# A change to a kernel

A Trainium2 kernel in Tile for eight cores. Each change is traced through the code before it is run; then its result is given, and at the end why.

## The inputs

From the reference program:

~~~python
D_MODEL = 2048
BATCH = 1
SEQ = 256
DEPTH = 1
A_HEADS = 8
A_HEAD_DIM = 128
A_WIDTH = A_HEADS * A_HEAD_DIM
MOBA_BLOCK = 256
MOBA_TOPK = 3
MOBA_Q_CHUNK = 16
ROPE_THETA = 500000.0
ROPE_DIM = A_HEAD_DIM // 4
R_HEADS = 8
R_KEY_DIM = 128
R_VAL_DIM = 128
R_KWIDTH = R_HEADS * R_KEY_DIM
R_VWIDTH = R_HEADS * R_VAL_DIM
R_CHUNK = 64
N_BRANCH = 2
D_FF = 4 * D_MODEL
D_IN = 3 * A_WIDTH + 2 * R_KWIDTH + 2 * R_VWIDTH + N_BRANCH * D_MODEL
EPS = 1e-6
kernel_name = "hybrid_moba_hgrn2_gated_merge_block"
_drawn_inputs = setup_float32
def setup_float32(seed: int = 0) -> dict:
    key = jax.random.key(0)
    ks = jax.random.split(key, 16)
    f32 = jnp.float32
    def nrm(k, shape, fan_in):
        return jax.random.normal(k, shape, f32) * (fan_in ** -0.5)
    def gain(k, shape):
        return 1.0 + 0.02 * jax.random.normal(k, shape, f32)
    return {
        "x": jax.random.normal(ks[0], (BATCH, SEQ, D_MODEL), f32),
        "w_in": nrm(ks[1], (DEPTH, D_MODEL, D_IN), D_MODEL),
        "b_gate": 0.02 * jax.random.normal(ks[2], (DEPTH, N_BRANCH, D_MODEL), f32),
        "attn_norm_g": gain(ks[3], (DEPTH, D_MODEL)),
        "q_norm_g": gain(ks[4], (DEPTH, A_HEAD_DIM)),
        "k_norm_g": gain(ks[5], (DEPTH, A_HEAD_DIM)),
        "hgrn_lb_logits": 0.5 * jax.random.normal(ks[6], (DEPTH + 1, R_KWIDTH), f32),
        "hgrn_out_norm_g": gain(ks[7], (DEPTH, R_VAL_DIM)),
        "w_up_a": nrm(ks[8], (DEPTH, A_WIDTH, D_MODEL), A_WIDTH),
        "w_up_r": nrm(ks[9], (DEPTH, R_VWIDTH, D_MODEL), R_VWIDTH),
        "w_out": nrm(ks[10], (DEPTH, D_MODEL, D_MODEL), D_MODEL),
        "mlp_norm_g": gain(ks[11], (DEPTH, D_MODEL)),
        "w_mlp1": nrm(ks[12], (DEPTH, D_MODEL, D_FF), D_MODEL),
        "w_mlp2": nrm(ks[13], (DEPTH, D_FF, D_MODEL), D_FF),
    }
def setup_float32(seed=0):
    import zlib
    import numpy as np
    out = dict(_drawn_inputs(seed))
    spreads = {}
    factors = {'b_gate': 8.0,
     'attn_norm_g': 7.369,
     'q_norm_g': 8.0,
     'k_norm_g': 8.0,
     'hgrn_lb_logits': 2.976,
     'hgrn_out_norm_g': 31.956,
     'mlp_norm_g': 9.127}
    for name, (base, spread) in spreads.items():
        noise = np.random.default_rng([zlib.crc32(name.encode()), seed]).standard_normal(out[name].shape)
        drawn = base * np.exp(spread * noise) if base else spread * noise
        out[name] = jnp.asarray(drawn.astype(out[name].dtype))
    for name, factor in factors.items():
        out[name] = (out[name] * factor).astype(out[name].dtype)
    return out
def setup_inputs():
    return {k: jnp.asarray(v).astype(jnp.bfloat16) for k, v in setup_float32(0).items()}
~~~

## The kernel

This version passes the check below. Parts that the changes do not touch are left out, as marked.

~~~python
import numpy as np
import concourse.bass as bass
from concourse import mybir
from concourse.libnrt import PhysicalAddress, logical_to_physical_core_id
from concourse.replica_groups import get_dma_mask_from_physical
BF = mybir.dt.bfloat16
F32 = mybir.dt.float32
U8 = mybir.dt.uint8
ACT = mybir.ActivationFunctionType
ALU = mybir.AluOpType
AX = mybir.AxisListType
EPS = 1e-6
CORES = ("core_a", "core_b", "hbm")
def input_shard_spec():
    return {
        "w_up_a": (None, None, CORES),
        "w_up_r": (None, None, CORES),
        "w_out": (None, None, CORES),
        "w_mlp1": (None, None, CORES),
        "b_gate": (None, None, CORES),
# ... lines 21 to 26 stand in the diff
    ang = pos[:, None] * inv[None, :]
    cos = np.cos(ang).astype(np.float32).reshape(2, 128, 16)
    sin = np.sin(ang).astype(np.float32).reshape(2, 128, 16)
    rope = np.concatenate([cos, cos, -sin, sin], axis=2).transpose(1, 0, 2)
# ... lines 31 to 38 left out
def _after(tc, later, first):
    tc.add_manual_dep(
        later.ins, first.ins.name,
        mybir.DependencyInfo(mybir.DependencyClass.Sync, mybir.DependencyReason.DATA),
        reason="a load issued behind an exchange",
    )
def kernel(tc, ins, outs):
    nc = tc.nc
    out = outs[0]
    V, S, G, T = nc.vector, nc.scalar, nc.gpsimd, nc.tensor
# ... lines 49 to 51 left out
    steps = []
    def at(place):
        def add(fn):
# ... lines 55 to 65 stand in the diff
         tc.sbuf_pool(name="cst", bufs=1) as cst, \
         tc.sbuf_pool(name="wts", bufs=1) as wts, \
         tc.sbuf_pool(name="act", bufs=1) as act, \
# ... lines 69 to 71 left out
        def sb(name, shape, dt=BF, pool=None, **kw):
            return (pool or act).tile(shape, dt, name=name, **kw)
        def mm_bank(name, shape):
            return pmm.tile(shape, F32, name=name, tag="mm")
        def sm_bank(name, shape, dt=F32):
            return psm.tile(shape, dt, name=name, tag="sm")
        e1 = [sb(f"e1_{b}", [128, 256]) for b in range(2)]
        r1 = [sb(f"r1_{b}", [128, 8, 256]) for b in range(2)]
        e2 = [sb(f"e2_{h}", [128, 2, 128]) for h in range(2)]
        r2 = [sb(f"r2_{h}", [128, 8, 2, 128]) for h in range(2)]
        e3 = [sb(f"e3_{h}", [128, 2, 128]) for h in range(2)]
# ... lines 83 to 96 stand in the diff
                for arm in tc.SwitchCoreId([mybir.EngineType.Pool], n=128):
                    even = arm.logical - arm.logical % 2
                    n = 0
                    for head in range(2):
# ... lines 101 to 103 left out
                        cc.remote_dma(dst[:, arm.logical % 2], src[:, head], remote_sem=sem_of[id(dst)],
                                      pid=to.pnc, routing_id=to.rid, dma_engine_mask=mask)
                cc.wait_inc(sem_of[id(dst)], n, acquire=[dst[:]])
            def gather(dst, src, pat="R p a t -> S p R a t"):
                n = cc.remote_dma_broadcast_einops(dst[:], src[:], remote_sem=sem_of[id(dst)], repeat=pat)
                cc.wait_inc(sem_of[id(dst)], n, acquire=[dst[:]])
# ... lines 110 to 113 left out
            nc.scalar.dma_start(out=vec[0:16, :], in_=ins["attn_norm_g"][0, :].rearrange("(k p) -> k p", p=128))
# ... lines 115 to 118 left out
            pid = nc.sync.partition_id()
            ident = sb("ident", [128, 128], pool=cst)
# ... lines 121 to 142 left out
            G.affine_select(out=causal[:], in_=causal[:], compare_op=ALU.is_ge, fill=-1e30, base=0, pattern=[[-1, 128]], channel_multiplier=1)
            def rsqrt(dst, src, mult, n):
                G.tensor_scalar(dst, src, mult, EPS, ALU.mult, ALU.add)
                G.tensor_tensor(dst, dst, mhalf[:, 0:n], ALU.pow)
            win = ins["w_in"]
            par = pid % 2
            def load_in(dst, col, width, a=0, n=16):
                return nc.sync.dma_start(out=dst[:, a:a + n, :], in_=win[0, a * 128:(a + n) * 128, bass.ds(pid * width + col, width)].rearrange("(k p) c -> p k c", p=128))
            def load_pair(dst, even_col, odd_col, a):
                c = pid * 128 + even_col + par * (odd_col - 128 - even_col)
                return nc.sync.dma_start(out=dst[:, a * 8:a * 8 + 8, :], in_=win[0, a * 1024:(a + 1) * 1024, bass.ds(c, 256)].rearrange("(k p) c -> p k c", p=128))
            def load_k(dst, src, a, n=8):
                return nc.sync.dma_start(out=dst[:, a * n:a * n + n, :], in_=src[a * n * 128:(a + 1) * n * 128, :].rearrange("(k p) c -> p k c", p=128))
            wA = sb("wA", [128, 16, 256], pool=wts, tag="w8_0")
            wB = sb("wB", [128, 16, 256], pool=wts, tag="w8_1")
            wC = sb("wC", [128, 16, 256], pool=wts, tag="wig")
            wG = sb("wG", [128, 16, 128], pool=wts)
            wg = [sb(f"wg{b}", [128, 16, 256], pool=wts, tag=f"w8_{2 + b}") for b in range(2)]
            for a in range(2):
# ... lines 162 to 175 stand in the diff
                    T.matmul(pwm[:], warm[:, 0:128], warm[:], start=True, stop=True)
            at(9.1)(_)
            banks = {}
            col = sb("col", [128, 32], F32, pool=cst)
            @at(12.3)
            def _():
                pv = sm_bank("pv", [128, 16], BF)
                T.transpose(pv[:], vec[0:16, :], ident[0:16, 0:16])
                V.tensor_copy(col[:, 0:16], pv[:])
            hT = sb("hT", [128, 16, 256])
            ss = sb("ss", [128, 2, 2], F32)
            rs = sb("rs", [128, 2], F32)
# ... lines 188 to 191 left out
            def turn(c, h):
# ... lines 193 to 195 left out
                pu = pmm.tile([128, 8 - m, 128], BF, name="pt2", tag="mm")
# ... lines 197 to 205 left out
            def _():
                for h in range(2):
                    S.activation(junk[h], x[h][:, 0:1024], ACT.Square, accum_out=ss[:, h, 0:1])
            dg = sb("dg", [128, 2, 128], F32, tag="tgt10")
            @at(16.5)
            def _():
                S.activation(junk[2], x[0][:, 1024:2048], ACT.Square, accum_out=ss[:, 0, 1:2])
                V.scalar_tensor_tensor(junk[3], x[1][:, 1024:2048], 1.0, x[1][:, 1024:2048], ALU.mult, ALU.mult, accum_out=ss[:, 1, 1:2])
                G.tensor_tensor(rs[:], ss[:, :, 0], ss[:, :, 1], ALU.add)
                rsqrt(rs[:], rs[:], 1.0 / 2048, 2)
            @at(19.0)
            def _():
                for h in range(2):
                    V.tensor_scalar(dg[:, h, :], identf[:], rs[:, h:h + 1], None, ALU.mult)
                G.tensor_scalar(rsh[:], rs[:], 0.5, 0.0, ALU.mult, ALU.add)
# ... lines 221 to 227 stand in the diff
                    T.matmul(prb[:, h, :], ones_f[:], dg[:, h, :], start=True, stop=True)
                S.copy(RB[:], prb[:].rearrange("p h t -> p (h t)"))
# ... lines 230 to 244 stand in the diff
                S.activation(lb[:, 3:4], lb[:, 3:4], ACT.Tanh, scale=0.5)
                V.tensor_scalar(hb[:], col[:, 16:20], 0.5, None, ALU.mult)
# ... lines 247 to 258 stand in the diff
                V.tensor_copy(mg[:], pv3[:])
            def proj_calls(w, c0, ps, t0=0, n=256, ks=range(16)):
                return [((lambda k=k: (ps(), w[:, k, c0:c0 + 128], hT[:, k, t0:t0 + n])), dict(start=(k == 0), stop=(k == 15))) for k in ks]
            def tok_calls(w, ps, h):
                return [((lambda k=k: (ps(), hT[:, k, h * 128:(h + 1) * 128], w[:, k, :])), dict(start=(k == 0), stop=(k == 15))) for k in range(16)]
            def open_bank(place, key, shape):
                at(place)(lambda: banks.__setitem__(key, mm_bank(key, shape)))
            def bank(key):
                return lambda: banks[key][:]
# ... lines 268 to 289 stand in the diff
                    if h == 0:
                        S.copy(dst, pB[:])
                    else:
# ... lines 293 to 323 stand in the diff
            f = sb("f", [128, 256], F32)
            KS = sb("KS", [128, 256], F32)
            Q = sb("Q", [128, 256], F32)
            QP = sb("QP", [128, 256], F32)
            tq = sb("tq", [128, 256], F32, tag="tgt11")
            tf = sb("tf", [128, 256], F32, tag="tgt00")
            QKd = sb("QKd", [128, 2, 256])
            tots = sb("tots", [128, 256], F32, tag="tgt01")
            AT7 = sb("AT7", [128, 128])
# ... lines 333 to 348 stand in the diff
                for h in range(2):
                    T.matmul(pd[:, h, :], QKd[:, 1, h * 128:(h + 1) * 128], QKd[:, 0, h * 128:(h + 1) * 128], start=True, stop=True)
                banks["pd"] = pd
            at(25.8)(lambda: V.copy_predicated(AT[:], masks[:, 7:8, :].to_broadcast([128, 2, 128]), banks["pd"][:]))
# ... lines 353 to 360 left out
            def level(l, place):
                c = 1 << l
                nb = 128 // c
                X = {}
                def copies():
                    X[0] = sb("X", [128, 256], pool=rot, tag="X", bufs=4)
                    S.copy(v4(X[0], c)[:, :, 0, :], v4(KS, c)[:, :, 0, :])
                    S.copy(v4(X[0], c)[:, :, 1, :], v4(QP, c)[:, :, 1, :])
                def grow():
                    t = tot(l)
                    V.tensor_tensor(v4(KS, c)[:, :, 0, :], v4(KS, c)[:, :, 0, :], t[:, :, 1:2].to_broadcast([128, nb, c]), ALU.mult)
                    V.tensor_tensor(v4(QP, c)[:, :, 1, :], v4(QP, c)[:, :, 1, :], t[:, :, 0:1].to_broadcast([128, nb, c]), ALU.mult)
                    if l < 6:
                        V.tensor_tensor(tot(l + 1).rearrange("p b w -> p (b w)"), t[:, :, 0], t[:, :, 1], ALU.mult)
                def product():
                    if l == 7:
                        p = sm_bank("pa7", [128, 128])
                        T.matmul(p[:], X[0][:, 0:128], X[0][:, 128:256], start=True, stop=True)
                        S.copy(AT7[:], p[:])
                        return
                    p = sm_bank("pa", [128, 2, 64])
                    for h in range(2):
                        T.matmul(p[:, h, :], X[0][:, h * 128:(h + 1) * 128],
                                 X[0][:, h * 128:(h + 1) * 128].rearrange("p (b w c) -> p b w c", w=2, c=c)[:, :, 1, :], start=True, stop=True)
                    X[1] = p
                def merge():
                    def hi(ap):
                        return ap.rearrange("p h (b w c) -> p h b w c", w=2, c=c)[:, :, :, 1, :]
                    nbh = nb // 2
# ... lines 390 to 402 stand in the diff
            sqr = sb("sqr", [128, 2], F32)
            nsq = sb("nsq", [128, 2], F32)
            ra = sb("ra", [128, 2, 2, 32], F32)
# ... lines 406 to 412 stand in the diff
                return rope[:, :, lo:lo + n].unsqueeze(1).to_broadcast([128, 2, 2, n])
            @at(26.3)
            def _():
                G.tensor_tensor(rqk[:], rB[:, :, 256:258], rs2[:].unsqueeze(1).to_broadcast([128, 2, 2]), ALU.mult)
# ... lines 417 to 429 stand in the diff
                    T.transpose(pq[:, h * 128:(h + 1) * 128], qg[:, 0, h, :], identf[:])
# ... lines 431 to 437 stand in the diff
                    T.matmul(pk[:, h * 128:(h + 1) * 128], qg[:, 1, h, :], dgk[:, h, :], start=True, stop=True)
                S.copy(qkT[:, 1, :], pk[:])
            mx = sb("mx", [128, 2], F32)
            ls = sb("ls", [128, 2], F32)
# ... lines 442 to 472 stand in the diff
                T.matmul(po[:, 1, :], rC[:, 1, 0, :], prT[:, 1, :], start=True, stop=False)
                T.matmul(po[:, 1, :], rC[:, 1, 1, :], prT[:, 2, :], start=False, stop=True)
                S.copy(e1[0][:], po[:].rearrange("p h t -> p (h t)"))
# ... lines 476 to 482 stand in the diff
                T.matmul(por[:, 0, :], AT[:, 0, :], rC[:, 0, 0, :], start=True, stop=True)
                T.matmul(por[:, 1, :], AT[:, 1, :], rC[:, 0, 1, :], start=True, stop=False)
                T.matmul(por[:, 1, :], AT7[:], rC[:, 0, 0, :], start=False, stop=True)
                for h in range(2):
# ... lines 487 to 509 stand in the diff
                key = f"pgt{h}{b}"
                open_bank(place - 0.01, key, [128, 2, 128])
                for j in range(2):
                    mms(place + 1.05 * j, proj_calls(wg[b], j * 128, (lambda j=j: banks[key][:, j, :]), h * 128, 128), 0.066)
                @at(place + 2.15)
                def _():
                    gs = sb("gs", [128, 2, 128], F32, pool=rot)
                    V.tensor_tensor(gs[:], banks[key][:], RB[:, ts].unsqueeze(1).to_broadcast([128, 2, 128]), ALU.mult)
# ... lines 518 to 550 stand in the diff
                    for j in range(2):
                        T.transpose(pxo[:, j, h * 128:(h + 1) * 128], xo[:, h, j * 128:(j + 1) * 128], ident[:])
                S.copy(xoT[:], pxo[:])
            x1T = sb("x1T", [128, 2, 256], F32, tag="j0")
            def out_proj(place, h):
                ts = slice(h * 128, (h + 1) * 128)
                def run():
# ... lines 558 to 615 stand in the diff
                V.tensor_tensor(dst, ur[:], ur[:], ALU.mult)
# ... lines 617 to 639 stand in the diff
                    V.tensor_copy(e4[h][:, n * 512:(n + 1) * 512], pn[:])
            def alltoall(h):
                inc = cc.remote_dma_broadcast_einops(r4[h][:], e4[h][:], remote_sem=sem_of[id(r4[h])], rearrange="R p (S c) -> S p R c")
# ... lines 643 to 668 stand in the diff
~~~

## The check

Each version is built for the chip and then run in the instruction-level simulator with its race detector on. The run must end, and the outputs must be finite and agree with the reference within bounds. A version can fail by a data race, a semaphore race, a deadlock, NaN or inf, wrong values, a read of memory that it has not written, or a refusal by the build. The simulator fills memory that was never written with NaN and refuses most reads of bytes that still belong to an earlier tile. Tile gives a tile its slot at its first write; tiles of one tag take their slots in the order in which the code first writes them, while other ready work may be reordered; a deadlock over slots is found when the kernel is built.

## Change 1, to the kernel above

~~~diff
--- before.py
+++ after.py
@@ -21,6 +21,18 @@
         "mlp_norm_g": (None, CORES),
         "hgrn_lb_logits": (None, CORES),
     }
+P2, P3, P4, P5, P6 = 31.8, 39.0, 45.4, 51.0, 67.8
+LEVELS = ((23.0, 24.4, 25.0), (23.7, 25.0, 25.9), (25.1, 26.1, 26.6), (25.8, 26.7, 27.3),
+          (26.7, 27.6, 28.3), (27.6, 28.2, 29.0), (28.4, 29.1, 29.9), (29.2, 29.8, 0))
+LOADS_C = (18.6, 19.6)
+LOADS_G = (22.4, 23.1, 24.6, 25.3)
+LOADS_GATE = ((26.2, 27.6), (29.4, 31.0))
+LOADS_UP = (34.2, 36.8)
+LOADS_OUT = (38.8, 41.8)
+LOADS_XO = 43.0
+LOADS_W1 = ((43.8, 0, 0), (47.4, 0, 1), (51.4, 1, 0), (52.6, 1, 1), (55.5, 2, 0), (56.8, 2, 1), (58.4, 3, 0), (60.0, 3, 1))
+LOADS_W2L = ((61.6, 0, 0), (63.2, 0, 1), (64.6, 1, 0), (66.4, 1, 1), (68.0, 2, 0), (69.6, 2, 1))
+LOADS_W2G = ((71.2, 0), (72.8, 1))
 def _tables():
     pos = np.arange(256, dtype=np.float32)
     inv = (500000.0 ** (-np.arange(0, 32, 2, dtype=np.float32) / 32)).astype(np.float32)
@@ -55,11 +67,19 @@
             steps.append((place, len(steps), fn))
             return fn
         return add
+    last = {}
+    def mm(*args, **kw):
+        last["pe"] = T.matmul(*args, **kw)
+    def paced(place, *loads):
+        def run():
+            for load in loads:
+                _after(tc, load(), last["pe"])
+        steps.append((place, len(steps), run))
     def mms(place, calls, each, size=4):
         for i in range(0, len(calls), size):
             def run(part=calls[i:i + size]):
                 for args, kw in part:
-                    T.matmul(*args(), **kw)
+                    mm(*args(), **kw)
             steps.append((place + i * each, len(steps), run))
     ET = mybir.EngineType
     with tc.manual_schedule(engines={ET.PE, ET.DVE, ET.Activation, ET.Pool, ET.SP}), \
@@ -83,14 +103,14 @@
         r3 = [sb(f"r3_{h}", [128, 8, 2, 128]) for h in range(2)]
         eq = sb("eq", [128, 2], F32)
         rq = sb("rq", [128, 8, 2], F32)
-        eu = [sb(f"eu_{i}", [128, 2, 256]) for i in range(2)]
-        ru = [sb(f"ru_{i}", [128, 8, 2, 256]) for i in range(2)]
+        eu = sb("eu", [128, 2, 256])
+        ru = sb("ru", [128, 8, 2, 256])
         r4 = [sb(f"r4_{h}", [128, 8, 256]) for h in range(2)]
         r5 = [sb(f"r5_{h}", [128, 8, 256]) for h in range(2)]
         rA = sb("rA", [128, 2, 256], F32)
         rB = sb("rB", [128, 2, 258], F32)
         rC = sb("rC", [128, 2, 2, 128])
-        shared = [rA, rB, rC] + r1 + r2 + r3 + [rq] + ru + r4 + r5
+        shared = [rA, rB, rC] + r1 + r2 + r3 + [rq, ru] + r4 + r5
         with tc.collective(replica_groups=[list(range(8))], shared_outs=[t[:] for t in shared], sems=len(shared)) as cc:
             sem_of = {id(t): cc.sems[i] for i, t in enumerate(shared)}
             def pair_swap(dst, src):
@@ -162,14 +182,28 @@
                 load_pair(wA, 4096, 3072, a)
             for a in range(2):
                 load_pair(wB, 0, 1024, a)
-            load_pair(wC, 5120, 2048, 0)
             xo = sb("xo", [128, 2, 256])
             wupt = sb("wupt", [128, 2, 8, 256], pool=wts, tag="wup")
             wo = sb("wo", [128, 16, 256], pool=wts)
             w1 = [sb(f"w1_{i}", [128, 16, 256], pool=wts) for i in range(2)]
             up_names = ("w_up_a", "w_up_r")
+            def load_up(b):
+                return nc.sync.dma_start(out=wupt[:, b], in_=ins[up_names[b]][0].rearrange("(k p) c -> p k c", p=128))
+            def load_xo():
+                return nc.sync.dma_start(out=xo[:], in_=ins["x"][0, :, bass.ds(pid * 256, 256)].rearrange("(h p) c -> p h c", p=128))
             def load_w1(i, a):
                 return load_k(w1[i], ins["w_mlp1"][0, :, i * 256:(i + 1) * 256], a)
+            for a in range(2):
+                paced(LOADS_C[a], lambda a=a: load_pair(wC, 5120, 2048, a))
+            for q in range(4):
+                paced(LOADS_G[q], lambda q=q: load_in(wG, 6144, 128, q * 4, 4))
+            for b in range(2):
+                for a in range(2):
+                    paced(LOADS_GATE[b][a], lambda b=b, a=a: load_in(wg[1 - b], (9216, 7168)[b], 256, a * 8, 8))
+            for b in range(2):
+                paced(LOADS_UP[b], lambda b=b: load_up(b))
+                paced(LOADS_OUT[b], lambda b=b: load_k(wo, ins["w_out"][0], b))
+            paced(LOADS_XO, load_xo)
             def _():
                 pwm = mm_bank("pwm", [128, 256])
                 for i in range(14):
@@ -221,7 +255,7 @@
                 G.tensor_tensor(rs2[:], rs[:], rs[:], ALU.mult)
                 G.tensor_scalar(rs2[:], rs2[:], 1.0 / 128, 0.0, ALU.mult, ALU.add)
             RB = sb("RB", [128, 256], F32)
-            @at(19.65)
+            @at(20.0)
             def _():
                 prb = sm_bank("prb", [128, 2, 128])
                 for h in range(2):
@@ -230,15 +264,18 @@
             hb = sb("hb", [128, 4], F32, pool=cst)
             lb = sb("lb", [128, 4], F32, pool=cst)
             gains = sb("gains", [128, 3, 128], F32, pool=cst)
-            @at(19.75)
+            @at(20.05)
             def _():
                 pv2 = sm_bank("pv2", [128, 25], BF)
                 T.transpose(pv2[:], vec[:], ident[0:25, 0:25])
+                banks["pv2"] = pv2
+            @at(21.5)
+            def _():
                 pg = sm_bank("pg", [128, 3, 128])
                 for j in range(3):
                     T.matmul(pg[:, j, :], ident[0:25, 22 + j:23 + j].to_broadcast([25, 128]), vec[:], start=True, stop=True)
-                banks["pv2"], banks["pg"] = pv2, pg
-            @at(20.8)
+                banks["pg"] = pg
+            @at(20.95)
             def _():
                 V.tensor_copy(col[:, 16:25], banks["pv2"][:, 16:25])
                 V.tensor_tensor(lb[:, 3:4], col[:, 20:21], col[:, 21:22], ALU.subtract)
@@ -247,12 +284,12 @@
                 V.tensor_scalar(lb[:, 0:1], lb[:, 3:4], 0.25, 0.75, ALU.mult, ALU.add)
                 V.tensor_scalar(lb[:, 1:2], lb[:, 3:4], -0.25, 0.25, ALU.mult, ALU.add)
                 V.tensor_scalar(lb[:, 2:3], lb[:, 3:4], 0.25, -0.25, ALU.mult, ALU.add)
-            @at(23.3)
+            @at(25.9)
             def _():
                 S.copy(gains[:, 0:2, :], banks["pg"][:, 0:2, :])
                 S.activation(gains[:, 2, :], banks["pg"][:, 2, :], ACT.Copy, scale=0.25)
             mg = sb("mg", [128, 2], F32, pool=cst)
-            @at(40.0)
+            @at(P2 + 1.0)
             def _():
                 pv3 = sm_bank("pv3", [128, 2], BF)
                 T.transpose(pv3[:], vec2[:], ident[0:2, 0:2])
@@ -268,22 +305,19 @@
             sA = sb("sA", [128, 2, 256], F32, tag="j0")
             sB = sb("sB", [128, 2, 258], F32, tag="j1")
             sC = sb("sC", [128, 2, 2, 128], tag="j2")
-            marks = {}
             for a in range(2):
                 open_bank(15.4, f"pA{a}", [128, 256])
                 mms(15.5 + a * 1.05, proj_calls(wA, a * 128, bank(f"pA{a}"), ks=range(8)), 0.131)
                 mms(17.6 + a * 1.05, proj_calls(wA, a * 128, bank(f"pA{a}"), ks=range(8, 16)), 0.131)
-                @at(20.3 + a * 0.3)
+                @at(18.4 + a * 1.05)
                 def _(a=a):
-                    marks["A"] = V.tensor_tensor(sA[:, a, :], banks[f"pA{a}"][:], RB[:], ALU.mult)
-            @at(20.9)
+                    S.copy(sA[:, a, :], banks[f"pA{a}"][:])
+            @at(19.6)
             def _():
                 pair_swap(rA, sA)
-                _after(tc, load_pair(wC, 5120, 2048, 1), marks["A"])
-                _after(tc, load_in(wG, 6144, 128, 0, 8), marks["A"])
             for h in range(2):
-                open_bank(20.05 + h * 2.3, f"pB{h}", [128, 2, 128])
-                mms(20.1 + h * 2.3, tok_calls(wB, bank(f"pB{h}"), h), 0.135)
+                open_bank(19.45 + h * 2.65, f"pB{h}", [128, 2, 128])
+                mms(19.5 + h * 2.65, tok_calls(wB, bank(f"pB{h}"), h), 0.135)
                 def evac(h=h):
                     pB = banks[f"pB{h}"]
                     dst = sB[:, :, h * 128:(h + 1) * 128]
@@ -293,31 +327,26 @@
                         V.tensor_copy(dst, pB[:])
                     for a in range(2):
                         jk = sb("jk", [128, 128], pool=rot)
-                        marks["B"] = S.activation(jk[:], pB[:, a, :], ACT.Square, accum_out=sB[:, a, 256 + h:257 + h])
-                at((22.85, 24.8)[h])(evac)
-            @at(25.3)
+                        S.activation(jk[:], pB[:, a, :], ACT.Square, accum_out=sB[:, a, 256 + h:257 + h])
+                at((22.4, 24.45)[h])(evac)
+            @at(24.6)
             def _():
                 pair_swap(rB, sB)
-                _after(tc, load_in(wG, 6144, 128, 8, 8), marks["B"])
-                _after(tc, load_in(wg[0], 7168, 256, 0, 8), marks["B"])
             for h in range(2):
-                open_bank(24.75 + h * 2.4, f"pC{h}", [128, 2, 128])
-                mms(24.8 + h * 2.4, tok_calls(wC, bank(f"pC{h}"), h), 0.14)
-                @at(27.3 + h * 2.4)
+                open_bank(24.35 + h * 2.65, f"pC{h}", [128, 2, 128])
+                mms(24.4 + h * 2.65, tok_calls(wC, bank(f"pC{h}"), h), 0.16)
+                @at(26.9 + h * 2.75)
                 def _(h=h):
-                    marks["C"] = S.activation(sC[:, :, h, :], banks[f"pC{h}"][:], ACT.Copy, scale=rs[:, h:h + 1])
-            @at(29.8)
+                    S.activation(sC[:, :, h, :], banks[f"pC{h}"][:], ACT.Copy, scale=rs[:, h:h + 1])
+            @at(29.7)
             def _():
                 pair_swap(rC, sC)
-                _after(tc, load_in(wg[0], 7168, 256, 8, 8), marks["C"])
-                for a in range(2):
-                    _after(tc, load_in(wg[1], 9216, 256, a * 8, 8), marks["C"])
             tg = sb("tg", [128, 2, 128], F32)
             gg = sb("gg", [128, 2, 128], F32)
             for h in range(2):
-                open_bank(29.5 + h * 1.2, f"pG{h}", [128, 128])
-                mms(29.6 + h * 1.2, tok_calls(wG, bank(f"pG{h}"), h), 0.07)
-                @at(30.85 + h * 1.2)
+                open_bank(29.65 + h * 1.1, f"pG{h}", [128, 128])
+                mms(29.7 + h * 1.1, tok_calls(wG, bank(f"pG{h}"), h), 0.07)
+                @at(31.2 + h * 0.7)
                 def _(h=h):
                     S.activation(tg[:, h, :], banks[f"pG{h}"][:], ACT.Tanh, scale=rsh[:, h:h + 1])
                     V.scalar_tensor_tensor(gg[:, h, :], tg[:, h, :], 1.0, gains[:, 2, :], ALU.add, ALU.mult)
@@ -333,16 +362,18 @@
             masks_v = masks[:]
             @at(21.4)
             def _():
+                V.tensor_tensor(rA[:, 0, :], rA[:, 0, :], RB[:], ALU.mult)
                 S.activation(tf[:], rA[:, 0, :], ACT.Tanh, scale=0.5)
+                V.tensor_tensor(rA[:, 1, :], rA[:, 1, :], RB[:], ALU.mult)
                 S.activation(tq[:], rA[:, 1, :], ACT.Tanh, scale=0.5)
-                S.activation(KS[:], tf[:], ACT.Identity, bias=lb[:, 1:2], scale=lb[:, 2:3])
+                G.tensor_scalar(KS[:], tf[:], lb[:, 2:3], lb[:, 1:2], ALU.mult, ALU.add)
                 V.tensor_scalar(f[:], tf[:], lb[:, 1:2], lb[:, 0:1], ALU.mult, ALU.add)
                 V.scalar_tensor_tensor(Q[:], tq[:], 1.0, rA[:, 1, :], ALU.add, ALU.mult)
                 V.tensor_tensor(QP[:], Q[:], f[:], ALU.mult)
                 G.tensor_copy(QKd[:, 0, :], Q[:])
-            @at(24.05)
-            def _():
-                S.activation(QKd[:, 1, :], tf[:], ACT.Identity, bias=lb[:, 1:2], scale=lb[:, 2:3])
+            @at(21.45)
+            def _():
+                G.tensor_scalar(QKd[:, 1, :], tf[:], lb[:, 2:3], lb[:, 1:2], ALU.mult, ALU.add)
             @at(25.0)
             def _():
                 pd = sm_bank("pd", [128, 2, 128])
@@ -390,13 +421,13 @@
                     V.copy_predicated(
                         hi(AT[:]), hi(masks[:, l:l + 1, :].to_broadcast([128, 2, 128])),
                         X[1][:].rearrange("p h (b c) -> p h b c", c=c))
-                at(place)(copies)
+                at(place[0])(copies)
                 if l < 7:
-                    at(place + 0.1)(grow)
-                    at(place + 1.35)(merge)
-                at(place + 0.75)(product)
-            for l in range(8):
-                level(l, 22.85 + 0.75 * l)
+                    at(place[0] + 0.1)(grow)
+                    at(place[2])(merge)
+                at(place[1])(product)
+            for l, place in enumerate(LEVELS):
+                level(l, place)
             scale = 128 ** -0.5
             qg = sb("qg", [128, 2, 2, 128], F32)
             rqk = sb("rqk", [128, 2, 2], F32)
@@ -406,7 +437,7 @@
             rb = sb("rb", [128, 2, 2, 32], F32)
             dgk = sb("dgk", [128, 2, 128], F32, tag="tgt10")
             qkT = sb("qkT", [128, 2, 256], F32)
-            @at(27.3)
+            @at(26.6)
             def _():
                 V.tensor_tensor(qg[:], rB[:, :, 0:256].rearrange("p j (h d) -> p j h d", h=2), gains[:, 0:2, :].unsqueeze(2).to_broadcast([128, 2, 2, 128]), ALU.mult)
             def tab(lo, n):
@@ -417,13 +448,13 @@
                 rsqrt(rqk[:].rearrange("p j h -> p (j h)"), rqk[:].rearrange("p j h -> p (j h)"), 1.0, 4)
                 G.tensor_tensor(rqk[:], rqk[:], rs[:].unsqueeze(1).to_broadcast([128, 2, 2]), ALU.mult)
                 G.tensor_scalar(sqr[:], rqk[:, 0, :], scale, 0.0, ALU.mult, ALU.add)
-            @at(28.2)
+            @at(27.1)
             def _():
                 V.tensor_tensor(ra[:], qg[:, :, :, 0:32], tab(0, 32), ALU.mult)
                 V.tensor_tensor(rb[:, :, :, 0:16], qg[:, :, :, 16:32], tab(32, 16), ALU.mult)
                 V.tensor_tensor(rb[:, :, :, 16:32], qg[:, :, :, 0:16], tab(48, 16), ALU.mult)
                 V.tensor_tensor(qg[:, :, :, 0:32], ra[:], rb[:], ALU.add)
-            @at(28.9)
+            @at(28.4)
             def _():
                 pq = sm_bank("pq", [128, 256])
                 for h in range(2):
@@ -431,7 +462,7 @@
                 V.tensor_copy(qkT[:, 0, :], pq[:])
                 for h in range(2):
                     S.activation(dgk[:, h, :], identf[:], ACT.Copy, scale=rqk[:, 1, h:h + 1])
-            @at(29.5)
+            @at(29.15)
             def _():
                 pk = sm_bank("pk", [128, 256])
                 for h in range(2):
@@ -442,31 +473,31 @@
             pr = sb("pr", [128, 2, 256])
             for h in range(2):
                 n = 128 * (h + 1)
-                @at(30.3 + 0.35 * h)
+                @at(30.0 + 0.35 * h)
                 def _(h=h, n=n):
                     sc = sm_bank("sc", [128, 256])
                     banks[f"sc{h}"] = sc
                     T.matmul(sc[:, 0:n], qkT[:, 0, h * 128:(h + 1) * 128], qkT[:, 1, 0:n], start=True, stop=False, skip_group_check=True)
                     T.matmul(sc[:, n - 128:n], ident[:], causal[:], start=False, stop=True, skip_group_check=True)
-                @at(30.8 + 0.5 * h)
+                @at(30.3 + 0.5 * h)
                 def _(h=h, n=n):
                     sc = banks[f"sc{h}"]
                     V.tensor_reduce(mx[:, h:h + 1], sc[:, 0:n], AX.X, ALU.max)
                     V.scalar_tensor_tensor(nsq[:, h:h + 1], mx[:, h:h + 1], -1.0, sqr[:, h:h + 1], ALU.mult, ALU.mult)
                     S.activation(pr[:, h, 0:n], sc[:, 0:n], ACT.Exp, bias=nsq[:, h:h + 1], scale=sqr[:, h:h + 1], accum_out=ls[:, h:h + 1])
-                @at(31.8 + 0.5 * h)
+                @at(31.1 + 0.2 * h)
                 def _(h=h, n=n):
                     V.reciprocal(ls[:, h:h + 1], ls[:, h:h + 1])
                     V.tensor_scalar(pr[:, h, 0:n], pr[:, h, 0:n], ls[:, h:h + 1], None, ALU.mult)
             prT = sb("prT", [128, 3, 128], tag="prT")
-            @at(33.0)
+            @at(32.2)
             def _():
                 pp = sm_bank("pp", [128, 3, 128], BF)
                 T.transpose(pp[:, 0, :], pr[:, 0, 0:128], ident[:])
                 T.transpose(pp[:, 1, :], pr[:, 1, 0:128], ident[:])
                 T.transpose(pp[:, 2, :], pr[:, 1, 128:256], ident[:])
                 V.tensor_copy(prT[:], pp[:])
-            @at(33.6)
+            @at(32.75)
             def _():
                 po = sm_bank("po", [128, 2, 128])
                 T.matmul(po[:, 0, :], rC[:, 1, 0, :], prT[:, 0, :], start=True, stop=True)
@@ -476,7 +507,7 @@
             so = sb("so", [128, 2], F32)
             ro = sb("ro", [128, 2], F32)
             orn = sb("orn", [128, 2, 128], tag="orn")
-            @at(30.9)
+            @at(31.6)
             def _():
                 por = sm_bank("por", [128, 2, 128])
                 banks["por"] = por
@@ -487,23 +518,18 @@
                     jk2 = sb("jk2", [128, 128], pool=rot)
                     S.activation(jk2[:], por[:, h, :], ACT.Square, scale=0.5, accum_out=so[:, h:h + 1])
                 rsqrt(ro[:], so[:], 1.0 / 128, 2)
-            @at(32.6)
+            @at(34.0)
             def _():
                 for h in range(2):
                     V.scalar_tensor_tensor(orn[:, h, :], banks["por"][:, h, :], ro[:, h:h + 1], gg[:, h, :], ALU.mult, ALU.mult)
                 pot = sm_bank("pot", [128, 2, 128], BF)
                 for h in range(2):
                     T.transpose(pot[:, h, :], orn[:, h, :], ident[:])
-                marks["e1"] = V.tensor_copy(e1[1][:], pot[:].rearrange("p h t -> p (h t)"))
+                V.tensor_copy(e1[1][:], pot[:].rearrange("p h t -> p (h t)"))
                 gather(r1[1], e1[1], "R p t -> S p R t")
-            @at(34.2)
+            @at(33.0)
             def _():
                 gather(r1[0], e1[0], "R p t -> S p R t")
-                for b in (1, 0):
-                    _after(tc, nc.sync.dma_start(out=wupt[:, b], in_=ins[up_names[b]][0].rearrange("(k p) c -> p k c", p=128)), marks["e1"])
-                _after(tc, nc.sync.dma_start(out=xo[:], in_=ins["x"][0, :, bass.ds(pid * 256, 256)].rearrange("(h p) c -> p h c", p=128)), marks["e1"])
-                for a in range(2):
-                    _after(tc, load_k(wo, ins["w_out"][0], a), marks["e1"])
             tgt = {}
             def gate(place, h, b):
                 ts = slice(h * 128, (h + 1) * 128)
@@ -518,33 +544,31 @@
                     t = tgt[h, b] = sb(f"tgt{h}{b}", [128, 2, 128], F32, tag=f"tgt{h}{b}")
                     for j in range(2):
                         S.activation(t[:, j, :], gs[:, j, :], ACT.Tanh, bias=hb[:, 2 * b + j:2 * b + j + 1], scale=0.5)
-            gate(32.0, 0, 0)
-            gate(34.3, 1, 0)
-            gate(36.5, 0, 1)
-            gate(38.7, 1, 1)
-            def up_merge(place, h, load):
+            gate(P2, 0, 1)
+            gate(P2 + 2.1, 0, 0)
+            gate(P2 + 4.2, 1, 1)
+            gate(P3 + 2.0, 1, 0)
+            def up_merge(place, h):
                 ts = slice(h * 128, (h + 1) * 128)
                 m = []
                 def branch(b):
                     pu = mm_bank("pu", [128, 2, 128])
                     for j in range(2):
                         for k in range(8):
-                            T.matmul(pu[:, j, :], wupt[:, b, k, j * 128:(j + 1) * 128], r1[b][:, k, ts], start=(k == 0), stop=(k == 7))
+                            mm(pu[:, j, :], wupt[:, b, k, j * 128:(j + 1) * 128], r1[b][:, k, ts], start=(k == 0), stop=(k == 7))
                     mb = sb(f"mb{b}", [128, 2, 128], F32, pool=rot, tag=f"mb{b}")
                     V.scalar_tensor_tensor(mb[:], tgt[h, b][:], 1.0, pu[:], ALU.add, ALU.mult)
                     m.append(mb)
                 def send():
-                    mark = V.tensor_tensor(e2[h][:], m[0][:], m[1][:], ALU.add)
+                    V.tensor_tensor(e2[h][:], m[0][:], m[1][:], ALU.add)
                     gather(r2[h], e2[h])
-                    for i, a in load:
-                        _after(tc, load_w1(i, a), mark)
-                at(place)(lambda: branch(1))
-                at(place + 1.05)(lambda: branch(0))
+                at(place)(lambda: branch(0))
+                at(place + 1.05)(lambda: branch(1))
                 at(place + 2.1)(send)
-            up_merge(41.0, 0, [])
-            up_merge(43.2, 1, [(0, 0), (0, 1)])
+            up_merge(P3, 0)
+            up_merge(P3 + 4.2, 1)
             xoT = sb("xoT", [128, 2, 256], F32, tag="j3")
-            @at(45.4)
+            @at(P3 + 6.35)
             def _():
                 pxo = sm_bank("pxo", [128, 2, 256], BF)
                 for h in range(2):
@@ -558,58 +582,56 @@
                     pw = mm_bank("pw", [128, 2, 128])
                     for j in range(2):
                         for k in range(16):
-                            T.matmul(pw[:, j, :], wo[:, k, j * 128:(j + 1) * 128], r2[h][:, k // 2, k % 2, :], start=(k == 0), stop=(k == 15))
+                            mm(pw[:, j, :], wo[:, k, j * 128:(j + 1) * 128], r2[h][:, k // 2, k % 2, :], start=(k == 0), stop=(k == 15))
                     V.scalar_tensor_tensor(x1T[:, :, ts], pw[:], 0.5, xoT[:, :, ts], ALU.mult, ALU.add)
-                    marks["e3"] = V.tensor_tensor(e3[h][:], x1T[:, :, ts], mg[:].unsqueeze(2).to_broadcast([128, 2, 128]), ALU.mult)
+                    V.tensor_tensor(e3[h][:], x1T[:, :, ts], mg[:].unsqueeze(2).to_broadcast([128, 2, 128]), ALU.mult)
                     gather(r3[h], e3[h])
                 at(place)(run)
-            out_proj(46.0, 0)
-            out_proj(48.5, 1)
+            out_proj(P4, 0)
+            out_proj(P4 + 3.0, 1)
             w1 += [sb(f"w1_{i}", [128, 16, 256], pool=wts, tag=t) for i, t in ((2, "w8_1"), (3, "wig"))]
-            w2l = [sb(f"w2l_{i}", [128, 2, 2048], pool=wts, tag=t) for i, t in enumerate(("w8_0", "wup"))]
-            w2g = [sb(f"w2g_{i}", [128, 8, 2, 256], pool=wts, tag=f"w8_{2 + i}") for i in range(2)]
-            @at(51.35)
-            def _():
-                mark = marks["e3"]
-                for i in range(1, 4):
-                    for a in range(2):
-                        _after(tc, load_w1(i, a), mark)
-                for i in range(2):
-                    for a in range(2):
-                        _after(tc, nc.sync.dma_start(out=w2l[i][:, a, :], in_=ins["w_mlp2"][0, bass.ds(pid * 1024 + 512 + i * 256 + a * 128, 128), :]), mark)
-                for i in range(2):
-                    for a in range(2):
-                        _after(tc, nc.sync.dma_start(
-                            out=w2g[i][:, :, a, :],
-                            in_=ins["w_mlp2"][0, :, bass.ds(pid * 256, 256)].rearrange("(r f p) c -> f p r c", f=8, p=128)[2 * i + a]), mark)
+            w2l = [sb(f"w2l_{i}", [128, 2, 2048], pool=wts, tag=t) for i, t in enumerate(("w8_0", "w8_2", "w8_3"))]
+            w2g = sb("w2g", [128, 8, 2, 256], pool=wts, tag="wup")
+            def load_w2l(i, a):
+                return nc.sync.dma_start(out=w2l[i][:, a, :], in_=ins["w_mlp2"][0, bass.ds(pid * 1024 + 256 + i * 256 + a * 128, 128), :])
+            def load_w2g(a):
+                return nc.sync.dma_start(
+                    out=w2g[:, :, a, :],
+                    in_=ins["w_mlp2"][0, :, bass.ds(pid * 256, 256)].rearrange("(r f p) c -> f p r c", f=8, p=128)[a])
+            for p, i, a in LOADS_W1:
+                paced(p, lambda i=i, a=a: load_w1(i, a))
+            for p, i, a in LOADS_W2L:
+                paced(p, lambda i=i, a=a: load_w2l(i, a))
+            for p, a in LOADS_W2G:
+                paced(p, lambda a=a: load_w2g(a))
             sx = sb("sx", [128, 2, 258], F32, tag="j1")
             r2s = sb("r2s", [128, 2], F32)
             x1 = sb("x1", [128, 2, 256], F32, tag="j2")
-            @at(51.3)
+            @at(P5 + 4.0)
             def _():
                 S.activation(sx[:, :, 0:256], x1T[:], ACT.Square)
+            @at(P5 + 6.3)
+            def _():
                 pss = sm_bank("pss", [128, 2])
                 for h in range(2):
                     for j in range(2):
                         T.matmul(pss[:, h:h + 1], sx[:, j, h * 128:(h + 1) * 128], ones_f[:, 0:1], start=(j == 0), stop=(j == 1))
-                V.tensor_copy(eq[:], pss[:])
-                gather(rq, eq, "R p a -> S p R a")
-            @at(60.0)
-            def _():
                 px1 = sm_bank("px1", [128, 2, 2, 128])
                 for h in range(2):
                     for j in range(2):
                         T.transpose(px1[:, h, j, :], x1T[:, j, h * 128:(h + 1) * 128], identf[:])
+                V.tensor_copy(eq[:], pss[:])
                 S.copy(x1[:], px1[:].rearrange("p h j c -> p h (j c)"))
-            @at(64.0)
+                gather(rq, eq, "R p a -> S p R a")
+            @at(P6 + 5.0)
             def _():
                 V.tensor_reduce(r2s[:], rq[:].rearrange("p r h -> p h r"), AX.X, ALU.add)
                 V.tensor_scalar(r2s[:], r2s[:], 1.0 / 2048, EPS, ALU.mult, ALU.add)
                 V.reciprocal(r2s[:], r2s[:])
-            ul = sb("ul", [128, 4, 256])
+            ul = sb("ul", [128, 6, 256])
             def up_mm(f, h, ps):
                 for k in range(16):
-                    T.matmul(ps, w1[f // 2][:, k, (f % 2) * 128:(f % 2) * 128 + 128], r3[h][:, k // 2, k % 2, :], start=(k == 0), stop=(k == 15))
+                    mm(ps, w1[f // 2][:, k, (f % 2) * 128:(f % 2) * 128 + 128], r3[h][:, k // 2, k % 2, :], start=(k == 0), stop=(k == 15))
             def relu2(dst, ps, n):
                 ur = sb(f"ur{n}", [128, n], F32, pool=rot)
                 S.activation(ur[:], ps, ACT.Relu)
@@ -617,23 +639,23 @@
             def half_tile(f, h):
                 ps = mm_bank("pmh", [128, 128])
                 up_mm(f, h, ps[:])
-                relu2(eu[f // 2][:, f % 2, h * 128:(h + 1) * 128], ps[:], 128)
-            for i, (f_, h) in enumerate(((0, 0), (1, 0), (0, 1), (1, 1), (2, 0), (3, 0), (2, 1), (3, 1))):
-                at(52.0 + 1.05 * i)(lambda f_=f_, h=h: half_tile(f_, h))
-            at(56.3)(lambda: gather(ru[0], eu[0]))
-            at(60.5)(lambda: gather(ru[1], eu[1]))
+                dst = eu[:, f, :] if f < 2 else ul[:, f - 2, :]
+                relu2(dst[:, h * 128:(h + 1) * 128], ps[:], 128)
             def full_tile(f):
                 pm = mm_bank("pm", [128, 2, 128])
                 for h in range(2):
                     up_mm(f, h, pm[:, h, :])
-                relu2(ul[:, f - 4, :], pm[:].rearrange("p h t -> p (h t)"), 256)
-            for f_ in range(4, 8):
-                at(60.4 + 2.1 * (f_ - 4))(lambda f_=f_: full_tile(f_))
+                relu2(ul[:, f - 2, :], pm[:].rearrange("p h t -> p (h t)"), 256)
+            for i, (f_, h) in enumerate(((0, 0), (1, 0), (0, 1), (1, 1))):
+                at(P5 + 1.05 * i)(lambda f_=f_, h=h: half_tile(f_, h))
+            at(P5 + 4.3)(lambda: gather(ru, eu))
+            for f_ in range(2, 8):
+                at(P5 + 2.1 * f_)(lambda f_=f_: full_tile(f_))
             e4 = [sb(f"e4_{h}", [128, 2048], tag=f"xe{h}") for h in range(2)]
             def down_local(h, n):
                 pn = mm_bank("pn", [128, 512])
-                for f in range(4):
-                    T.matmul(pn[:], ul[:, f, h * 128:(h + 1) * 128], w2l[f // 2][:, f % 2, n * 512:(n + 1) * 512], start=(f == 0), stop=(f == 3))
+                for f in range(6):
+                    mm(pn[:], ul[:, f, h * 128:(h + 1) * 128], w2l[f // 2][:, f % 2, n * 512:(n + 1) * 512], start=(f == 0), stop=(f == 5))
                 if n % 2 == 0:
                     S.copy(e4[h][:, n * 512:(n + 1) * 512], pn[:])
                 else:
@@ -643,26 +665,32 @@
                 cc.wait_inc(sem_of[id(r4[h])], inc, acquire=[r4[h][:]])
             for h in range(2):
                 for n in range(4):
-                    at(69.0 + 4.2 * h + 1.05 * n)(lambda h=h, n=n: down_local(h, n))
-                at(73.2 + 4.2 * h)(lambda h=h: alltoall(h))
+                    at(P6 + 6.3 * h + 1.57 * n)(lambda h=h, n=n: down_local(h, n))
+                at(P6 + 6.3 + 6.3 * h)(lambda h=h: alltoall(h))
+            P7 = P6 + 12.6
             e5 = [sb(f"e5_{h}", [128, 256], tag=t) for h, t in enumerate(("prT", "orn"))]
             def down_shared(h):
                 pz = mm_bank("pz", [128, 256])
                 banks[f"pz{h}"] = pz
-                for f in range(4):
+                for f in range(2):
                     for r in range(8):
-                        T.matmul(pz[:], ru[f // 2][:, r, f % 2, h * 128:(h + 1) * 128], w2g[f // 2][:, r, f % 2, :], start=(f == 0 and r == 0), stop=(f == 3 and r == 7))
-            def fold(h):
+                        mm(pz[:], ru[:, r, f, h * 128:(h + 1) * 128], w2g[:, r, f, :], start=(f == 0 and r == 0), stop=(h == 0 and f == 1 and r == 7))
+                if h == 1:
+                    for r in range(8):
+                        mm(pz[:], ident[:], r4[h][:, r, :], start=False, stop=(r == 7))
+            @at(P7 - 1.5)
+            def _():
                 red = sb("red", [128, 256], F32, pool=rot, tag="mb0")
-                V.tensor_reduce(red[:], r4[h][:].rearrange("p r c -> p c r"), AX.X, ALU.add)
-                V.scalar_tensor_tensor(x1[:, h, :], red[:], r2s[:, h:h + 1], x1[:, h, :], ALU.mult, ALU.add)
+                V.tensor_reduce(red[:], r4[0][:].rearrange("p r c -> p c r"), AX.X, ALU.add)
+                V.scalar_tensor_tensor(x1[:, 0, :], red[:], r2s[:, 0:1], x1[:, 0, :], ALU.mult, ALU.add)
             def finish(h):
                 V.scalar_tensor_tensor(e5[h][:], banks[f"pz{h}"][:], r2s[:, h:h + 1], x1[:, h, :], ALU.mult, ALU.add)
                 gather(r5[h], e5[h], "R p f -> S p R f")
+            def store(h):
                 nc.sync.dma_start(out=out[0, h * 128:(h + 1) * 128, :], in_=r5[h][:].rearrange("p r c -> p (r c)"))
             for h in range(2):
-                at(77.5 + 4.2 * h)(lambda h=h: down_shared(h))
-                at(77.6 + 4.2 * h)(lambda h=h: fold(h))
-                at(81.7 + 4.2 * h)(lambda h=h: finish(h))
+                at(P7 + 2.1 * h)(lambda h=h: down_shared(h))
+                at(P7 + 2.1 + 3.1 * h)(lambda h=h: finish(h))
+                at(P7 + 6.5 + h)(lambda h=h: store(h))
             for _, _, fn in sorted(steps, key=lambda s: s[:2]):
                 fn()
~~~

### Trace

1. Hunks in diff order.
 - Constants: P2..P6, LEVELS and the LOADS_* tables, all places in the step list.
 - `mm` records the last matmul in `last["pe"]`; `paced` issues loads behind it.
 - eu and ru become single tiles; `shared` drops by one entry and `sems=len(shared)` follows.
 - wC, wG, wg, wupt, wo and xo loads move to `paced` steps.
 - prb, pv2 and pg (sm banks) and the lb and gains steps move.
 - sA is now copied raw; rA is multiplied by RB after the swap; marks are removed.
 - KS and QKd[:, 1] move to GpSimd.
 - Levels, qg/qkT, softmax, por and gathers are re-timed.
 - Gate order changes, along with up_merge branch order; wupt is loaded b=0 first.
 - w2l becomes three tiles (tags w8_0, w8_2, w8_3); w2g is one tile (tag wup).
 - ul grows to 6; down_local runs f in range(6); down_shared runs 2 f and, for h=1, folds r4 on the PE.

2. Space. ul grows by 2*256*2 = 1024 B per partition. One eu (1024 B) and one ru (8*2*256*2 = 8192 B) disappear. w2l tiles are 2*2048*2 = 8192 B, and wg under w8_2/w8_3 is 16*256*2 = 8192 B, so no tag grows. The total shrinks.

3. Does `paced` ever read `last["pe"]` before it is set? The first paced place is 18.6; `mms(15.5 ...)` goes through `mm`. `sorted(steps, key=lambda s: s[:2])` runs 15.5 first, so the key exists.

4. Early loads against readers, in step order. wC halves at 18.6 and 19.6, read from 24.4. wG quarters at 22.4, 23.1, 24.6, 25.3, read from 29.7. wg[1] at 26.2 and 27.6, read by gate(0,1) at 31.8; wg[0] at 29.4 and 31.0, read by gate(0,0) at 33.9. Columns `(9216, 7168)[b]` go to `wg[1 - b]`: 9216 to wg[1], 7168 to wg[0], the old mapping. Every writer precedes its reader.

5. Scale of rA. Is dropping RB from sA lost? `V.tensor_tensor(rA[:, 0, :], rA[:, 0, :], RB[:], ALU.mult)` and the same for index 1 restore it before each Tanh. RB is written at 20.0, and tokens lie along the free axis of both. `cc.wait_inc(..., acquire=[dst[:]])` precedes the in-place write. The values agree.

6. GpSimd operands. `G.tensor_scalar(KS[:], tf[:], lb[:, 2:3], lb[:, 1:2], ALU.mult, ALU.add)` reads SBUF only: tf, and lb from pool cst. The Trainium skill's PSUM page bars GpSimd from PSUM; none is touched here. The arithmetic tf*lb2 + lb1 equals the old Identity with scale and bias. lb is finished at 20.95, before 21.4.

7. sm banks. pg is written at 21.5 and read at 25.9. Between them are pa of level 0 (24.4, merged 25.0), pd (25.0, read 25.8) and pa of level 1 (25.0, merged 25.9). The buffer count stands in left-out lines, so exhaustion cannot be formed; the readers of pg on ScalarE do not depend on pd or pa1. gains is complete at 25.9 and read by qg at 26.6.

8. Levels. Copies at 23.0, 23.7, 25.1, ... 29.2, each after the previous grow (place + 0.1). X has bufs=4: level 0 lives 23.0 to 24.4, level 3 starts at 25.8, level 7 product at 29.8. The last merge at 29.9 precedes por at 31.6. No reuse is early.

9. Gate tags. tgt01 was tots, last read by grow of level 6 at 28.5; gate(0,1) writes tgt01 at 33.95. dgk under tgt10 is last read at 29.15. gate(1,0) writes tgt[1,0] at 41.0 + 2.15 = 43.15, and `up_merge(P3 + 4.2, 1)` starts branch(0) at 43.2. wupt at 34.2 and 36.8 precedes 39.0; wo at 38.8 and 41.8 precedes 45.4; xo at 43.0 precedes 45.35.

10. w1. w1[0] at 43.8 and 47.4, read at 51.0. w1[1] at 51.4 and 52.6, read by full_tile(2) at 55.2. w1[2] at 55.5 and 56.8, read at 59.4. w1[3] at 58.4 and 60.0, read at 63.6. These hold.

11. w2l. Are all three tiles written before down_local? The table is `(61.6, 0, 0), (63.2, 0, 1), (64.6, 1, 0), (66.4, 1, 1), (68.0, 2, 0), (69.6, 2, 1)`. Readers stand at `P6 + 6.3 * h + 1.57 * n` with P6 = 67.8. First trip h=0, n=0 is at 67.8: f=0..3 read w2l[0] and w2l[1], written by 66.4. f=4 reads `w2l[f // 2][:, f % 2, ...]` = w2l[2][:, 0], whose only writer is the step at 68.0. f=5 reads w2l[2][:, 1], written at 69.6. So 67.8 sorts ahead of both.
 Next trip n=1 at 69.37: w2l[2][:, 0] is there, w2l[2][:, 1] (69.6) is not. A middle trip n=2 at 70.94 and the last, h=1 n=3 at 78.81, come after both.

12. Could something else order it? The steps are called in sorted order, so the matmul is traced before the DMA, and Tile sees a read followed by a later write: the dependency is write after read, making the load wait, not the matmul. `paced` additionally ties the load at 68.0 to `last["pe"]`, which is that very down_local's last matmul. No earlier line writes w2l[2] under any name; its tag w8_3 held wg[1], a different tile. A tile receives its slot at first write, so f=4 at 67.8 reads a tile without written bytes.

13. Remaining places. w2g loads at 71.2 and 72.8 precede down_shared at 80.4, and wupt's last read is about 44.25. In down_shared h=1, `mm(pz[:], ident[:], r4[h][:, r, :], ...)` continues the group with stop at r=7; h=0 stops at f=1, r=7. That PE sum is scaled once by r2s in finish, as the fold for h=0 is. Index range: `pid * 1024 + 256 + i * 256 + a * 128` ends at pid*1024 + 1024, in bounds.

14. Weighing. The only fault found is step 11, and it is fixed by program order on every schedule: down_local(0, 0) uses w2l[2] before its load exists. The forecast is a read of memory not yet written or still another tile's.

Verdict before the run: it reads memory that it has not written, or goes out of bounds (chance of passing: 4 in 100).

### Result

The version read memory that it had not written, or went out of bounds.

~~~text
concourse.bass_interp.WorkerFailure: Worker process crashed during simulation: 1 (exit code 1), 2 (exit code 1), 3 (exit code 1), 4 (exit code 1), 5 (exit code 1), 6 (exit code 1), 7 (exit code 1), 8 (exit code 1)
Worker 1 raised RuntimeError: Attempt to read data for sbuf tensor w2l_2_247 (id: 104) accessed memory that's potentially conflicting with
- wg1_186 (line 93, id: 47)
(The other workers' errors are in this exception's `raised`, and on stderr.)
~~~

## Trying a fix

Step 11 found it: w2l_2_247 (id 104) is `w2l[2]`, and the leftover bytes of wg1_186 (line 93, id 47) are `wg[1]` in their shared tag w8_3. Worker 1 reports that early read. Both w2l[2] loads must precede the step at P6 = 67.8.

~~~diff
--- before.py
+++ after.py
@@ -32,5 +32,5 @@
 LOADS_XO = 43.0
 LOADS_W1 = ((43.8, 0, 0), (47.4, 0, 1), (51.4, 1, 0), (52.6, 1, 1), (55.5, 2, 0), (56.8, 2, 1), (58.4, 3, 0), (60.0, 3, 1))
-LOADS_W2L = ((61.6, 0, 0), (63.2, 0, 1), (64.6, 1, 0), (66.4, 1, 1), (68.0, 2, 0), (69.6, 2, 1))
+LOADS_W2L = ((61.6, 0, 0), (63.2, 0, 1), (64.6, 1, 0), (66.4, 1, 1), (66.9, 2, 0), (67.4, 2, 1))
 LOADS_W2G = ((71.2, 0), (72.8, 1))
 def _tables():
~~~

At 66.9 and 67.4 both halves are written before down_local(0, 0) reads them, and each load follows full_tile(7) at 65.7, already issued. The last reader of wg[1] is gate(1, 1) near 38, so the slot is free. No tile or count changes. The build had passed. What remains is a race or wrong value in the tail, where down_shared folds r4[1] on the PE, which the stopped run did not reach. Chance of passing: 87 in 100.

The patched version passed the check.

The pass confirms the cause: both halves of w2l[2] are now traced before down_local(0, 0), and nothing shows in the tail that the stopped run did not reach. The patch cures the fault without extra order; it was not run on a chip. It gives up the pacing of two loads behind down_local's matmuls: the loads at 66.4, 66.9 and 67.4 all follow full_tile(7). The printed code shows no other place to mend.

## Why change 1 failed

The deciding rule comes from the code. Steps are called in the order of `sorted(steps, key=lambda s: s[:2])`, and Tile draws dependencies in that traced order, so a read traced before its tile's load has no producer to wait for. Before the change the w2l loads stood in the step at 51.35, ahead of down_local at 69.0.

By the code a chip would be harmed too: the matmuls would multiply ul by gate weights left in the slot and put wrong sums in e4[0] columns 0 to 1023. Not run.

The trace in hindsight. Step 11 decided it, and step 12 holds: the load waits for the matmul, not the matmul for the load. Step 7 left the sm buffer count open, and step 9's last read of tots rests on the left-out `tot`. A deadlock over slots is found when the kernel is built, and the failing version was built, so the sm banks did not deadlock. The patched version has the same sm and tag order, and its full run showed no fault at either place.

To carry over. When loads become steps with their own places, compare each piece's latest load place with its first reader's place, piece by piece, and redo it when the tile count or the reader's loop grows, as w2l went from two tiles to three and `range(4)` to `range(6)`.
